# A change to a kernel

A Trainium2 kernel in raw Bass. Each change is traced through the code before it is run; then its result is given, and at the end why.

## The inputs

From the reference program:

~~~python
D_MODEL = 1024
BATCH = 1
SEQ = 512
DEPTH = 1
CTX_LEN = 256
GRID_W = 64
N_MIXERS = 2
EPS = 1e-6
N_MOD = 6
HG_EXPAND = 128
HG_HEADS = D_MODEL // HG_EXPAND
HG_DV = D_MODEL // HG_HEADS
HG_CHUNK = 64
N_HG_PROJ = 5
POOL_WINDOWS = (2, 4, 8, 16)
POOL_GROUPS = len(POOL_WINDOWS)
POOL_GDIM = D_MODEL // POOL_GROUPS
N_EXPERTS = 16
N_EXPERT_GROUPS = 4
EXPERTS_PER_GROUP = N_EXPERTS // N_EXPERT_GROUPS
TOP_K = 2
D_EXPERT = 256
DEPTH_2 = 2
CHUNK = 64
N_CONV_LAYERS = (DEPTH_2 + 1) // 2
N_GDN_LAYERS = DEPTH_2 // 2
CONV_WIDTH = 3
GDN_HEADS = 8
GDN_HEAD_DIM = D_MODEL // GDN_HEADS
GDN_QK_DIM = GDN_HEADS * GDN_HEAD_DIM
GDN_V_DIM = GDN_HEADS * GDN_HEAD_DIM
GDN_CONV_WIDTH = 4
GDN_IN_DIM = 2 * GDN_QK_DIM + 2 * GDN_V_DIM + 2 * GDN_HEADS
N_GROUPS = 8
EXPERTS_PER_GROUP_2 = 8
N_EXPERTS_2 = N_GROUPS * EXPERTS_PER_GROUP_2
D_EXPERT_2 = D_MODEL // 4
D_SHARED = D_MODEL // 2
MOE_BLOCK = 128
NORM_EPS = 1e-6
_drawn_inputs = setup_inputs
def setup_inputs(seed=0):
    out = dict(first_inputs(seed))
    for name, value in second_inputs(seed + 1).items():
        if name != "x":
            out[name + "_2"] = value
    return out
def setup_inputs(seed=0):
    import zlib
    import numpy as np
    out = dict(_drawn_inputs(seed))
    spreads = {}
    factors = {'ctx': 27.267,
     'c_ctx': 6.793,
     'hg_lb_bwd': 2.975,
     'gdn_norm_w_2': 14.11,
     'moe_group_b_2': 5.052,
     'moe_expert_b_2': 5.57,
     'hg_lb_fwd': 4.157}
    for name, (base, spread) in spreads.items():
        noise = np.random.default_rng([zlib.crc32(name.encode()), seed]).standard_normal(out[name].shape)
        drawn = base * np.exp(spread * noise) if base else spread * noise
        out[name] = __import__('jax').numpy.asarray(drawn.astype(out[name].dtype))
    for name, factor in factors.items():
        out[name] = (out[name] * factor).astype(out[name].dtype)
    return out
~~~

## The kernel

This version passes the check below. Parts that the changes do not touch are left out, as marked.

~~~python
F = 1024
NTOK = 512
NCTX = 256
EPS = 1e-6
class Dry:
    def __getattr__(self, name):
        return lambda *a, **k: self
    def __enter__(self):
        return self
    def __exit__(self, *a):
        return False
    def __gt__(self, other):
        return self
class Line:
# ... lines 15 to 27 left out
    def wait_ge(self, *marks):
        for m in marks:
            if m is not None and m[1] > self.passed.get(m[0], 0):
                self.e.wait_ge(m[0], m[1])
                self.passed[m[0]] = m[1]
# ... lines 33 to 56 left out
        before, self.held[i] = self.held.get(i), done
        return i, before
def program(nc, I, out):
# ... lines 60 to 123 left out
    P, V, A, G = (Line(n, sem(n + "_done"), marks) for n in ("pe", "ve", "ac", "gp"))
# ... lines 125 to 132 left out
    def at(*label):
        m = marks.get(label)
        if m is None and not state["dry"]:
            raise KeyError(label)
        return m
# ... lines 138 to 176 left out
    def ts(o, a, s1, s2, op0, op1, *label):
        V.wait_ge(V.here())
        if s2 is None:
# ... lines 180 to 203 left out
    def sel(o, i, pattern, base, cm, *label, op=ALU.is_ge, fillv=0.0):
        G.wait_ge(G.here())
        G.e.affine_select(out=o, in_=i, pattern=pattern, compare_op=op, fill=fillv,
                          base=base, channel_multiplier=cm).then_inc(*G.mark(*label))
# ... lines 208 to 313 left out
        G.e.iota(ioti, pattern=[[1, 128]], base=0, channel_multiplier=0).then_inc(*G.mark())
# ... lines 315 to 838 left out
        before = None
# ... lines 840 to 910 left out
    def transposed2_ve(dst, name, ab_=None, full=None):
        for k in range(9):
            if k < 8 and ab_ is not None and k % 2 == 0:
                V.wait_ge(at("ps", name, k))
                ts(full[:, k, :], bank(name, k), ab_[:, k:k + 1], ab_[:, 8 + k:9 + k], ALU.mult, ALU.add, "ev", name, k)
            if k:
                j = k - 1
                V.wait_ge(at("hi", name, j))
                tt(dst[1][:, j, :], full[:, j, :] if full is not None else bank(name, j), dst[0][:, j, :].bitcast(f32), ALU.subtract,
                   "lo" if full is not None else "ev", name, j)
    def transposed2_ac(dst, name, ab_=None, full=None):
        for k in range(9):
            if k < 8 and ab_ is not None and k % 2:
                A.wait_ge(at("ps", name, k))
                act(full[:, k, :], bank(name, k), ACT.Identity, "ev", name, k, scale=ab_[:, k:k + 1], bias=ab_[:, 8 + k:9 + k])
            if k:
                j = k - 1
                A.wait_ge(at("ps", name, j), at("ev", name, j) if full is not None else None)
                act(dst[0][:, j, :], full[:, j, :] if full is not None else bank(name, j), ACT.Copy, "hi", name, j)
# ... lines 930 to 1000 left out
    def gate_pe():
# ... lines 1002 to 1013 left out
        prep_pe(MO[0])
# ... lines 1015 to 1019 left out
    def gate_ve():
# ... lines 1021 to 1048 left out
        for u in range(2):
# ... lines 1050 to 1056 left out
            prep_ve(MO[0], u)
# ... lines 1058 to 1067 left out
        for u in range(4):
            if u < 2:
                high(("ps", "g", u + 2, 1), "g", u + 2)
            for p in range(2):
                A.wait_ge(at("ps", "g", u, p))
                act(sg[:, 2 * p:2 * p + 2, 256 * u:256 * u + 256], two(bank("g", u, p)), ACT.Silu, "ev", "g", u, p)
            if u == 2:
                row_ac(grow, "g1row")
                turn_gated_ac(0)
                turn_gated_ac(1)
                high(("ps", "wo", 0, 1), "wo", 0)
        turn_gated_ac(2)
        turn_gated_ac(3)
        tables()
        for u in range(3):
            high(("ps", "wo", u + 1, 1), "wo", u + 1)
    def gate_gp():
        G.end("hgrn")
        meet(G, "hgrn")
        row_gp(m1[:, 16:24, 0], view(10240, F), "g1row", at("gts"))
        G.wait_ge(G.here())
        for i, a in enumerate((ABS1[:, 32:48], abn[0][1], abn[1][1])):
            G.e.dma_start(ab_d[i].rearrange("s (k p) -> p s k", p=128), a.rearrange("p (s k) -> p s k", k=8),
                          allow_slow_non_contiguous=True).then_inc(*D("ab_d").next("ab_d"))
        G.wait_ge(at("ab_d"))
        for i, a in enumerate(abm):
            G.e.dma_start(a.rearrange("p (s k) -> p s k", k=8), ab_d[i].rearrange("s (p k) -> p s k", p=128),
                          allow_slow_non_contiguous=True).then_inc(*D("abp").next("ld", "abp"))
    XN, H2T = view(4096, 4, F), view(8192, 8, 512)
    RT0 = 12288
    XG = [view(16384, F), spare[:, 2048:3072]]
    XGT = [view(19456 + 1024 * i, 8, 128) for i in range(2)]
    SG = [view(21504 + 256 * i, 256) for i in range(2)]
    AA = [view(22016 + 256 * i, 256) for i in range(2)]
    AT = [view(22528 + 256 * i, 2, 128) for i in range(2)]
# ... lines 1103 to 1113 stand in the diff
    RTY = view(31816, 64)
    FROW = view(27136, F)
    YG = [view(16384 + 1024 * t, F) for t in range(4)]
    def square(src, c, *label):
        act(DIAG, src, ACT.Square, accum_out=rs[:, c:c + 1])
        rsqrt(rs[:, c:c + 1], F, *label)
    def norm_x(name, t):
        A.wait_ge(at("sq2", name, t))
        act(XN[:, t, :], x[:, t, :], ACT.Copy, "xn", name, t, scale=rs[:, 4 + t:5 + t])
    def norm_mixed_ve(name, t):
        V.wait_ge(at("sq2", name, t))
        ts(XN[:, t, :].rearrange("q (k p) -> q k p", k=8), x[:, t, :].rearrange("q (p k) -> q k p", k=8), rs[:, 4 + t:5 + t], None, ALU.mult, None, "xn", name, t)
    def norm_x_ve(name, t):
        V.wait_ge(at("sq2", name, t))
        ts(XN[:, t, :], x[:, t, :], rs[:, 4 + t:5 + t], None, ALU.mult, None, "xn", name, t)
    def tiles_ve(first, second):
        for i in range(5):
            if i < 4:
                first(i)
            if i:
                second(i - 1)
    def tiles_ac(name, first, after):
        for i in range(6):
            if i < 4:
                first(i)
            if 1 <= i <= 4:
                after(i - 1)
            if i >= 2:
                norm_x(name, i - 2)
    def again_ac(name, t):
        A.wait_ge(at("x", name, t))
        square(x[:, t, :], 4 + t, "sq2", name, t)
    def norm1_ac():
        for t in range(4):
            A.wait_ge(at("x1", t))
            square(x[:, t, :], 4 + t, "sq2", "h", t)
            if t == 3:
                h2T_ac(MO[0], 0)
        for t in range(1, 4):
            h2T_ac(MO[0], t)
    def norm1_ve():
        for t in range(4):
# ... lines 1156 to 1161 left out
            if t == 3:
                h2T_ve(MO[0], 0)
        h2T_ve(MO[0], 1)
        norm_mixed_ve("h", 3)
        for t in (2, 3):
            h2T_ve(MO[0], t)
# ... lines 1168 to 1207 left out
    class Moe:
        def __init__(self, i, before, NE, ab_, weights, shared, gate_col, router):
# ... lines 1210 to 1214 left out
            self.NB = self.NS + self.NV
# ... lines 1216 to 1222 left out
            tmp, NB, NOV = self.tmp, self.NB, self.NOV
# ... lines 1224 to 1238 left out
            if i == 0:
                self.yi = tmp(4, 2).bitcast(i32)
            self.tokf, self.ws = tmp(NB, 4), tmp(NB)
            self.tz, self.idx = tmp(NB), tmp(NB).bitcast(i32)
            self.ei, self.eii, self.nvi = tmp(NOV), tmp(NOV).bitcast(i32), tmp(1).bitcast(i32)
            self.ybuf = [view(o + 1024 * t, F) for t in range(4) for o in (4096, 8192)]
# ... lines 1245 to 1256 left out
    MO = [Moe(0, "h", 16, abm[0], (I["moe_w_gate"][0], I["moe_w_up"][0], I["moe_w_down"][0]), None, m1[:, 40:48, 0], [I["router_w"]])]
    for i in range(2):
        MO.append(Moe(i + 1, "cg"[i], 64, abm[i + 1], (I["moe_w_gate_2"][i], I["moe_w_up_2"][i], I["moe_w_down_2"][i]),
# ... lines 1260 to 1280 left out
    def router_sp(m):
        if m.i:
            S.wait_ge(at("ps", "L", m.i - 1))
        c = 0
        for src in m.router:
            n = src.shape[1]
            S.e.dma_start(m.wr[:, :, c:c + n], src.rearrange("(p k) n -> p k n", p=128), allow_slow_non_contiguous=True).then_inc(*D(f"router{m.i}").next("router", m.i))
            c += n
# ... lines 1289 to 1304 left out
    def done_with(m, n, w):
        return ("ps", "down", m.i, n) if w == 2 else ("ps", "gu", m.i, n, w)
# ... lines 1307 to 1347 left out
            expert_sp(m, turn, n, w, h)
        S.wait_ge(at("xn_d", m.i), at("ps", "h2T", m.i, 3, 1))
        expert_sp(m, slots(9), 1, 0, 2)
        expert_sp(m, slots(10), 1, 0, 3)
        expert_sp(m, slots(14), 1, 1, 0)
        for q in range(2, 4):
            piece_sp(m, q)
        for h in range(1, 4):
            expert_sp(m, turn, 1, 1, h)
    def moe_sp(m, turn):
        if m.shared:
            begin_sp(m, turn)
        else:
            state["slots"][20] = m.after
            moe_load(m, turn, 0, (0, 1))
            moe_load(m, turn, 1, (0, 1))
            state["slots"].update({8: m.after, 9: None, 10: None, 17: ("ps", "L", m.i), 18: ("ps", "L", m.i)})
            S.wait_ge(at("xn_d", m.i), at("ps", "h2T", m.i, 3, 1))
            moe_load(m, slots(9, 10), 0, (2,))
            S.wait_ge(at("xg", m.i, 0))
            moe_load(m, slots(17, 18), 2, (0,))
            moe_load(m, slots(8), 2, (1,), (0,))
            moe_load(m, turn, 2, (1,), (1,))
        for n in range(m.NP):
            if m.shared and 2 <= n <= 5:
                piece_sp(m, n + 2)
            if m.shared and n in (6, 8):
                if n == 6:
                    state["slots"][11] = ("tokf2", m.i)
                else:
                    state["slots"][8] = ("ps", "sh", m.i, 1, 1, 1)
                shared_down_sp(m, n // 8)
            if n > 1 or n and m.shared:
                moe_load(m, turn, n - 1, (2,))
            if (0 if m.shared else 1) < n < m.NP - 1:
# ... lines 1383 to 1390 stand in the diff
                S.wait_ge(at("x", "m2", t))
                S.e.dma_start(out[0, t * 128:(t + 1) * 128, :], x[:, t, :]).then_inc(*D("out").next("out"))
        elif m.shared:
            S.wait_ge(at("ps", "cm", m.i, m.NB - 1, 3, 1))
        else:
            S.wait_ge(at("comb", m.i, 7))
    def turn_pe(m, n):
        turn = state["units"]
        ba, bb = take(turn, "ta", m.i, n), take(turn, "tb", m.i, n)
        P.wait_ge(at("xg", m.i, n))
        for k in range(8):
            i = tr((ba, bb)[k // 4][:, (k % 4) * 128:(k % 4) * 128 + 128], XG[n % 2][:, k * 128:(k + 1) * 128])
        i.then_inc(*P.mark("ps", "turn", m.i, n))
    def gate_up_pe(m, n, between=None):
        turn = state["units"]
        b2 = take(turn, "gu", m.i, n, 0), take(turn, "gu", m.i, n, 1)
        P.wait_ge(at("ev", "ta", m.i, n), at("ev", "tb", m.i, n))
        for w, b in enumerate(b2):
            P.wait_ge(*(at("ld", "m", m.i, n, w, h) for h in range(m.G_)))
            us = [unit("m", m.i, n, w, h) for h in range(m.G_)]
            for k in range(8):
                for h in range(m.G_):
                    i = mm(b[m.hs2[h], 0:256], XGT[n % 2][:, k, m.C * h:m.C * h + m.W], us[h][:, k, :], k == 0, k == 7)
            i.then_inc(*P.mark("ps", "gu", m.i, n, w))
            if between and w == 0:
# ... lines 1416 to 1421 stand in the diff
        P.wait_ge(at("ev", "gu", m.i, n, 1))
        for f in range(2):
            i = tr(b[:, f * 128:(f + 1) * 128], AA[n % 2][:, f * 128:(f + 1) * 128])
        i.then_inc(*P.mark("ps", "hid", m.i, n))
    def down_pe(m, n):
        turn = state["units"]
        b2 = take(turn, "down", m.i, n, 0), take(turn, "down", m.i, n, 1)
        P.wait_ge(at("ev", "hid", m.i, n), *(at("ld", "m", m.i, n, 2, h) for h in range(m.G_)))
        us = [unit("m", m.i, n, 2, h, k=2) for h in range(m.G_)]
        for f, b in enumerate(b2):
            for k in range(2):
                for h in range(m.G_):
                    i = mm(b[m.hs2[h], :], AT[n % 2][:, k, m.hs2[h]], us[h][:, k, f * 512:(f + 1) * 512], k == 0, k == 1)
            i.then_inc(*P.mark(*(("ps", "down", m.i, n) if f else ("ps", "down0", m.i, n))))
    def combine_pe(m, n):
        P.wait_ge(at("W", m.i, n), at("ev", "down", m.i, n, 1))
        for t in range(4):
            for f in range(2):
                b = take(state["units"], "cm", m.i, n, t, f)
                for j in range(2):
                    i = mm(b, WT[:, 128 * t:128 * t + 128], YP[j][:, 512 * f:512 * f + 512], j == 0, j == 1)
                i.then_inc(*P.mark("ps", "cm", m.i, n, t, f))
    def late_pe(b, n, t, f, first, last):
        W, rows_ = LATE_WT[late(n)], LATE_ROWS[late(n)]
        for j in range(2):
            i = mm(b, W[:, 128 * t:128 * t + 128], rows_[j][:, 512 * f:512 * f + 512], first and j == 0, last and j == 1)
        return i
    def combine_extra_pe(m, n):
        P.wait_ge(at("W", m.i, n), at("ev", "down", m.i, n, 1))
        for t in range(4):
# ... lines 1452 to 1458 stand in the diff
            for f in range(2):
                b4[t, f] = take(state["units"], "cm", m.i, z, t, f)
                late_pe(b4[t, f], a, t, f, True, False)
        P.wait_ge(at("ev", "down", m.i, z, 1))
        for t in range(4):
            for f in range(2):
                if t > 1:
                    b4[t, f] = take(state["units"], "cm", m.i, z, t, f)
                    late_pe(b4[t, f], a, t, f, True, False)
                late_pe(b4[t, f], z, t, f, False, True).then_inc(*P.mark("ps", "cm", m.i, z, t, f))
    def shared_pe(m):
        turn = state["side"]
        for p in range(2):
            for w in range(2):
                b2 = [take(turn, "sh", m.i, p, w, f) for f in range(2)]
                for h in range(2):
                    u = unit("sh", m.i, p, w, h, k=4, n=1024)
                    P.wait_ge(at("ld", "sh", m.i, p, w, h))
                    for f, b in enumerate(b2):
                        for k in range(4):
                            P.wait_ge(at("h2", m.i, 4 * h + k))
                            i = mm(b, u[:, k, f * 128:(f + 1) * 128], H2T[:, 4 * h + k, :], h + k == 0, h == 1 and k == 3)
                        if f:
                            i.then_inc(*P.mark("ps", "sh", m.i, p, w, h))
                        yield
        for t in range(4):
            for n in range(2):
                b = take(turn, "sd", m.i, t, n)
                P.wait_ge(at("ld", "sd", m.i, 0), at("ld", "sd", m.i, 1), at("ev", "sh", m.i, 1, 1, 1))
                for k in range(4):
                    i = mm(b, SHA[:, k, t * 128:(t + 1) * 128], unit("sd", m.i, k // 2, k=2)[:, k % 2, n * 512:(n + 1) * 512], k == 0, k == 3)
                i.then_inc(*P.mark("ps", "sd", m.i, t, n))
                yield
    BB = [view(o, 8, 128) for o in (24576, 23552, 23552)]
# ... lines 1493 to 1556 left out
    def moe_pe(m):
# ... lines 1558 to 1570 left out
                logits_pe(m, 0)
                logits_pe(m, 1)
            if t == 1 and m.i == 0:
                logits_turned_pe(m, 0)
        if m.i:
            logits_pe(m, 2)
            logits_pe(m, 3).then_inc(*P.mark("ps", "L", m.i))
        else:
            for t in range(1, 4):
                logits_turned_pe(m, t)
            logits_back_pe(m, some)
        more = shared_pe(m) if m.shared else iter(())
        next(more, None)
        positions_pe(m)
        next(more, None)
        tokens_pe(m, "tok", 0, m.NS)
        for _ in range(2):
            next(more, None)
        if m.i == 0:
            row_pe(DIAG, ("row", m.i), state["side"])
        turn_pe(m, 0)
        for n in range(m.NP):
            early = int(n > 0 and side_steps(n) > 0)
            if m.shared is None and n:
                gate_up_pe(m, n, hidden_between_pe(m, n - 1))
            else:
                gate_up_pe(m, n, more if early else None)
            for _ in range(side_steps(n) - early):
                next(more, None)
            if m.shared and n == 0:
                shares_pe(m, "share", m.NS)
            if m.shared and n:
                hidden_pe(m, n - 1)
            if m.shared is None:
                if n + 1 < m.NP:
                    turn_pe(m, n + 1)
                else:
                    hidden_pe(m, n)
            if n:
                down_pe(m, n - 1)
            if m.shared and n + 1 < m.NP:
                turn_pe(m, n + 1)
            if m.shared and n == m.NP - 1:
                hidden_pe(m, n)
            if m.shared and n:
                combine_pe(m, n - 1)
            if n == 1:
                tokens_pe(m, "tok2", m.NS, m.NB)
                shares_pe(m, "share2", m.NV)
            if n == m.row_at:
                row_pe(DIAG, ("row", m.i), state["side"])
            if n == 6 and m.i == 0:
                row_pe(DIAG, "frow", state["side"])
        count = count_of(m, P)
        down_pe(m, m.NP - 1)
        def one(n):
            turn_pe(m, n)
            if m.shared:
                combine_pe(m, n - 1)
            gate_up_pe(m, n)
            hidden_pe(m, n)
            down_pe(m, n)
            if m.shared is None:
                combine_extra_pe(m, n)
        overflow(m, P, count, one)
        if m.shared:
            combine_pe(m, m.NB - 1)
        else:
            combine_late_pe(m)
    def turn_ve(m, n):
        i, b = n % 2, bank("ta", m.i, n)
        V.wait_ge(at("ps", "turn", m.i, n), at("ps", "gu", m.i, n - 2, 1) if n > 1 else None)
        for k in range(4):
            ts(XGT[i][:, k, :], b[:, k * 128:(k + 1) * 128], m.ab[:, k:k + 1], m.ab[:, 8 + k:9 + k], ALU.mult, ALU.add, "ev", "ta", m.i, n)
    def gate_up_ve(m, n):
        V.wait_ge(at("ps", "gu", m.i, n, 1), at("ev", "gu", m.i, n, 0), at("ps", "hid", m.i, n - 2) if n > 1 else None)
        tt(AA[n % 2].rearrange("s (k p) -> s k p", k=2), SG[n % 2].rearrange("s (p k) -> s k p", k=2),
           bank("gu", m.i, n, 1)[:, 0:256].rearrange("s (p k) -> s k p", k=2), ALU.mult, "ev", "gu", m.i, n, 1)
    def hidden_ve(m, n):
        V.wait_ge(at("ps", "hid", m.i, n), at("ps", "down", m.i, n - 2) if n > 1 else None)
        cp(AT[n % 2], bank("hid", m.i, n)[:, 0:256].rearrange("p (f s) -> p f s", s=128), "ev", "hid", m.i, n)
    def down_ve(m, n):
        if m.shared:
            for f in range(2):
                V.wait_ge(at("ps", "down" if f else "down0", m.i, n), at("hi", "y", m.i, n, f))
                stt(YP[1][:, 512 * f:512 * f + 512], bank("down", m.i, n, f), m.ws[:, n:n + 1], YP[0][:, 512 * f:512 * f + 512].bitcast(f32),
                    ALU.mult, ALU.subtract, "ev", "down", m.i, n, f)
            return
        if n >= LATE:
            hi, lo = LATE_ROWS[late(n)]
            V.wait_ge(at("ps", "frow", 1))
            for f in range(2):
                c = slice(512 * f, 512 * f + 512)
                V.wait_ge(at("ps", "down" if f else "down0", m.i, n))
                tt(DIAG[:, c], bank("down", m.i, n, f), GROW[:, c], ALU.mult, "gy", m.i, n, f)
            for f in range(2):
                c = slice(512 * f, 512 * f + 512)
                V.wait_ge(at("hi", "y", m.i, n, f))
                stt(lo[:, c], DIAG[:, c], m.ws[:, n:n + 1], hi[:, c].bitcast(f32), ALU.mult, ALU.subtract, "ev", "down", m.i, n, f)
            return
        V.wait_ge(at("y", m.i, n - 2) if n > 1 else at("ev", ("row", m.i), 1))
        for f in range(2):
            c = slice(512 * f, 512 * f + 512)
            V.wait_ge(at("ps", "down" if f else "down0", m.i, n))
            tt(YB[n % 2][:, c], bank("down", m.i, n, f), GROW[:, c], ALU.mult, "ev", "down", m.i, n, f)
    def where_ve(m, n):
# ... lines 1677 to 1683 stand in the diff
            o = x[:, t, 512 * f:512 * f + 512]
            V.wait_ge(at("ps", "cm", m.i, n, t, f))
            tt(o, bank("cm", m.i, n, t, f), o, ALU.add, "ev", "cm", m.i, n, t, f)
    def mix_ve(m, t):
        V.wait_ge(at("comb", m.i, 2 * t))
        stt(m.ybuf[2 * t], m.ybuf[2 * t], m.w12[:, t, 0:1], x[:, t, :], ALU.mult, ALU.add)
        V.wait_ge(at("comb", m.i, 2 * t + 1))
        stt(x[:, t, :], m.ybuf[2 * t + 1], m.w12[:, t, 1:2], m.ybuf[2 * t], ALU.mult, ALU.add)
    def combine_ve(m, n, tiles=range(4)):
        for t in tiles:
            for f in range(2):
                o, b = XN[:, t, 512 * f:512 * f + 512], bank("cm", m.i, n, t, f)
                V.wait_ge(at("ps", "cm", m.i, n, t, f))
                if n:
                    tt(o, b, o, ALU.add, "ev", "cm", m.i, n, t, f)
                else:
                    cp(o, b, "ev", "cm", m.i, n, t, f)
    def shared_ve(m):
        for p in range(2):
            for j in range(8):
                if j == 7:
                    for f in range(2):
                        o = SHA[:, 2 * p + f, :]
                        V.wait_ge(at("ps", "sh", m.i, p, 1, 1), at("ev", "sh", m.i, p, 0, f))
                        tt(o, o, bank("sh", m.i, p, 1, f), ALU.mult, "ev", "sh", m.i, p, 1, f)
                yield
        for t in range(4):
            for n in range(2):
                o = XN[:, t, n * 512:(n + 1) * 512]
                V.wait_ge(at("ps", "sd", m.i, t, n))
                stt(o, bank("sd", m.i, t, n), m.sgate[:, t:t + 1], o, ALU.mult, ALU.add, "ev", "sd", m.i, t, n)
                yield
    def steps(n):
        for _ in range(n):
            yield
    BIG = 1024.0
    def first_max(a, n, g, oh, mx, cand, mn=None, label=()):
# ... lines 1721 to 1723 left out
        mn = RTY[:, 0:g] if mn is None else mn
# ... lines 1725 to 1845 left out
    def more_places_ve(m, step):
        NE, NTH, NOV = m.NE, m.NTH, m.NOV
# ... lines 1848 to 1850 left out
            V.wait_ge(at("ps", "tok", m.i))
            big = RTX[:, 1024:1024 + NE * NTH].rearrange("p (e n) -> p e n", n=NTH)
            tt(big, bc(m.cn.unsqueeze(2), NE, NTH), bc(m.th.unsqueeze(1), NE, NTH), ALU.is_gt)
            red(m.nov, big, ALU.add)
            V.wait_ge(V.here())
            V.e.tensor_tensor_scan(m.ove, ones[:, 0:NE], m.nov, 0.0, ALU.mult, ALU.add).then_inc(*V.mark())
            tt(m.ovs, m.ove, m.nov, ALU.subtract)
            cand = RTX[:, 1024:1024 + 8 * NE].rearrange("p (t e) -> p t e", e=NE)
            tt(cand, m.oh, bc(m.ovs.unsqueeze(1), 8, NE), ALU.mult)
            red(f8(m.oo), cand, ALU.add)
        elif step == 1:
            pp, ee, oo, bb, ff = m.pp, m.ee, m.oo, m.bb, m.ff
            big = RTX[:, 1024:1024 + 8 * NTH].rearrange("p (e n) -> p e n", n=NTH)
            tt(big, bc(f8(pp).unsqueeze(2), 8, NTH), bc(m.th.unsqueeze(1), 8, NTH), ALU.is_ge)
            red(f8(bb), big, ALU.add)
            stt(pp, bb, -float(m.C), pp, ALU.mult, ALU.add)
            ts(ff, bb, 1.0, None, ALU.min, None)
            stt(oo, bb, float(NE - 1), oo, ALU.add, ALU.add)
            tt(oo, oo, ee, ALU.subtract)
            tt(oo, oo, ff, ALU.mult)
            tt(ee, ee, oo, ALU.add)
            if m.i == 0:
                stt(m.yi, ee, float(m.C), pp, ALU.mult, ALU.add, "yi", m.i)
            unit_of(m)
            unit_hots(m, m.NS, m.NB)
            cp(m.rr, pp)
            row_hots(m, "ohtok2", m.i)
            shares_ve(m, "share2", m.NV)
        elif step == 2:
            big = RTX[:, 0:NOV * NE].rearrange("p (j e) -> p j e", e=NE)
            V.wait_ge(at("ps", "tok2", m.i))
            share_ve(m, "share2", m.NS, m.NB)
            tt(big, bc(m.ove.unsqueeze(1), NOV, NE), bc(iota[:, 0:NOV].unsqueeze(2), NOV, NE), ALU.is_le)
            red(m.ei, big, ALU.add)
            ts(m.eii, m.ei, float(NE - 1), None, ALU.min, None)
# ... lines 1886 to 1894 stand in the diff
    def moe_ve(m):
        route_ve(m)
        gates_of_ve(m, 0)
        more_places_ve(m, 0)
        more = shared_ve(m) if m.shared else iter(())
        turn_ve(m, 0)
        gates_of_ve(m, 1)
        if m.shared:
            shares_ve(m, "share", m.NS)
            columns_ve(m, 0, m.NS)
            where_ve(m, 0)
            for _ in range(4):
                next(more)
# ... lines 1908 to 1913 stand in the diff
            if m.shared and n == 0:
                share_ve(m, "share", 0, m.NS)
            if m.shared and n:
                hidden_ve(m, n - 1)
            if m.shared is None:
                if n + 1 < m.NP:
# ... lines 1920 to 1927 stand in the diff
                turn_ve(m, n + 1)
            if m.shared and n == m.NP - 1:
                hidden_ve(m, n)
            if m.shared and n:
                combine_ve(m, n - 1)
                where_ve(m, n)
# ... lines 1934 to 1942 stand in the diff
                combine_ve(m, n - 1)
                where_ve(m, n)
            gate_up_ve(m, n)
            hidden_ve(m, n)
            down_ve(m, n)
            if m.shared is None:
                where_late_ve(m, n)
                for t in range(4):
                    late_ve(m, n, t)
        overflow(m, V, count, one)
        if m.shared:
            name = f"m{m.i}"
            def post(t):
                V.wait_ge(at("sq", name, t), at("yg", m.i, t))
                stt(x[:, t, :], YG[t], rs[:, t:t + 1], x[:, t, :], ALU.mult, ALU.add, "x", name, t)
            combine_ve(m, m.NB - 1, (0, 1))
            for t in range(4):
                post(t)
                if t < 2:
                    combine_ve(m, m.NB - 1, (t + 2,))
                if t and m.i == 1:
                    norm_x_ve(name, t - 1)
            if m.i == 1:
                norm_x_ve(name, 3)
            return
        def final(t):
# ... lines 1969 to 1981 stand in the diff
        final(3)
        norm_x_ve("m0", 2)
        norm_x_ve("m0", 3)
    def turn_ac(m, n):
        i, b = n % 2, bank("tb", m.i, n)
        A.wait_ge(at("ps", "turn", m.i, n), at("ps", "gu", m.i, n - 2, 1) if n > 1 else None)
        for k in range(4, 8):
            act(XGT[i][:, k, :], b[:, (k - 4) * 128:(k - 3) * 128], ACT.Identity, "ev", "tb", m.i, n, scale=m.ab[:, k:k + 1], bias=m.ab[:, 8 + k:9 + k])
    def gate_up_ac(m, n):
        A.wait_ge(at("ps", "gu", m.i, n, 0), at("ev", "gu", m.i, n - 2, 1) if n > 1 else None)
        act(SG[n % 2], bank("gu", m.i, n, 0)[:, 0:256], ACT.Silu, "ev", "gu", m.i, n, 0)
    def down_ac(m, n):
        if m.shared:
            for f in range(2):
                A.wait_ge(at("ps", "down" if f else "down0", m.i, n), at("ps", "cm", m.i, n - 1, 3, 1) if n else at("ev", "share", m.i), at("ev", "share2", m.i) if n >= m.NS else None)
                act(YP[0][:, 512 * f:512 * f + 512], bank("down", m.i, n, f), ACT.Copy, "hi", "y", m.i, n, f, scale=m.ws[:, n:n + 1])
# ... lines 1998 to 2004 stand in the diff
                act(hi[:, c], DIAG[:, c], ACT.Copy, "hi", "y", m.i, n, f, scale=m.ws[:, n:n + 1])
            return
        A.wait_ge(at("ev", "down", m.i, n, 1))
        A.e.dma_start(m.y_d[128 * n:128 * n + 128, :], YB[n % 2]).then_inc(*D(f"y{n % 2}").next("y", m.i, n))
    def shared_ac(m):
        for p in range(2):
            for j in range(8):
                if j == 3:
                    for f in range(2):
                        A.wait_ge(at("ps", "sh", m.i, p, 0, 1), at("ps", "gu", m.i, 0, 0))
                        act(SHA[:, 2 * p + f, :], bank("sh", m.i, p, 0, f), ACT.Silu, "ev", "sh", m.i, p, 0, f)
                yield
    def h2T_ac(m, t):
        A.wait_ge(at("xn", m.before, t))
        A.e.dma_start(xn_d[128 * t:128 * t + 128, :], XN[:, t, :]).then_inc(*D(f"xn_d{m.i}").next("xn_d", m.i))
        A.wait_ge(at("ps", "h2T", m.i, t, 1))
        act(H2T[:, 4:8, t * 128:(t + 1) * 128], bank("h2T", m.i, t, 1).rearrange("p (k s) -> p k s", s=128), ACT.Copy, "ev", "h2T", m.i, t, 1)
    def moe_ac(m):
        A.wait_ge(at("ld", "abp"))
        if m.i == 0:
            A.wait_ge(at("ps", "LT", m.i, 3))
            act(m.LT[0:16, :], bank("LT", m.i)[0:16, :], ACT.Copy, "ev", "LT", m.i)
            A.wait_ge(at("ev", "L", m.i))
            act(m.L, m.L, ACT.Exp, "Le", scale=-1.0)
        else:
            A.wait_ge(at("ps", "L", m.i))
            for k in range(8):
                act(H2T[:, k, :], H2T[:, k, :], ACT.Identity, "h2", m.i, k, scale=m.ab[:, k:k + 1], bias=m.ab[:, 8 + k:9 + k])
            A.wait_ge(at("v2", m.i))
            act(m.gl, m.gl, ACT.Exp)
            act(m.sgate, m.sgate, ACT.Exp, scale=-1.0)
            act(m.v12[:, :, 1], m.v12[:, :, 1], ACT.Exp, "v2e", m.i)
        more = shared_ac(m) if m.shared else iter(())
        if m.i == 0:
            row_ac(GROW, ("row", m.i))
        turn_ac(m, 0)
        for n in range(m.NP):
            gate_up_ac(m, n)
            for _ in range(4 * (n == 0) + side_steps(n)):
                next(more, None)
            if n == m.NP - 1:
                for _ in more:
                    pass
                tables()
            if m.shared is None and n + 1 < m.NP:
                turn_ac(m, n + 1)
            if n:
                down_ac(m, n - 1)
            if m.shared and n + 1 < m.NP:
                turn_ac(m, n + 1)
            if n == m.row_at:
                row_ac(GROW, ("row", m.i))
            if n == 6 and m.i == 0:
                row_ac(FROW, "frow")
        count = count_of(m, A)
        down_ac(m, m.NP - 1)
        def one(n):
            turn_ac(m, n)
            gate_up_ac(m, n)
            tables()
            down_ac(m, n)
# ... lines 2066 to 2072 stand in the diff
            for t in range(4):
                if t < 3:
                    first(t + 1)
                again_ac(name, t)
            return
        first(0)
        for t in range(4):
            if t < 3:
                first(t + 1)
            if m.i == 1:
                again_ac(name, t)
    def gather_gp(m, n):
        d = D(f"xg{n % 2}") if n < m.NP else state["over"][m.i][n - m.NS]
        G.wait_ge(at("idx" if n < m.NS else "idx2", m.i), at("xn_d", m.i), at("zx", m.i), at("ps", "turn", m.i, n - 2) if n > 1 else None)
        G.e.indirect_dma_start(
            out=XG[n % 2][0:m.G_ * m.C], out_offset=None, in_=xn_d,
            in_offset=bass.IndirectOffsetOnAxis(ap=m.idx[0:m.G_ * m.C, n:n + 1], axis=0),
            bounds_check=NTOK - 1, oob_is_err=False).then_inc(*d.next("xg", m.i, n))
    def moe_gp(m):
        G.wait_ge(at(*m.after))
        fill(m.M[:, 4:5], 0.0, "mz", m.i)
        for o in XG:
            fill(o, 0.0, "zx", m.i)
        if m.i == 0:
            G.wait_ge(at("sq2", m.before, 3))
            row_gp(m.gate_col, DIAG, ("row", m.i))
        for n in range(m.NP):
            gather_gp(m, n)
            if n == 5 and m.shared:
                G.wait_ge(at("sq2", m.before, 3), at("ps", "gu", m.i, 1, 1))
# ... lines 2103 to 2114 stand in the diff
                    bounds_check=LATE * m.R - 1, oob_is_err=False).then_inc(*state["comb"][i].next("comb", m.i, i))
        count = count_of(m, G)
        overflow(m, G, count, lambda n: gather_gp(m, n))
        if m.shared:
            fill(RTY[:, 0:1], 0.0, "passed", m.i)
            for t in range(4):
                G.wait_ge(at("ev", ("row", m.i), 1), at("ev", "cm", m.i, m.NB - 1, t, 1))
                gtt(YG[t], XN[:, t, :], GROW, ALU.mult, "yg", m.i, t)
    wc = I["conv_in_w_2"][0]
    hc2 = part(18432), part(27136)
    YT = view(12288, 8, 512)
    y2 = part(8192), part(12288)
    CG = [view(16384 + 512 * i, 512) for i in range(2)]
    U = [view(17408 + 512 * i, 512) for i in range(2)]
    cw = lambda i, f: colB[:, 96 + 8 * i + f:97 + 8 * i + f]
    TODO = [(p, s) for p in range(4) for s in (1, 2, 0)]
    def weights_of(ws, mine):
        for n, w in enumerate(ws):
            if n + 1 < len(ws):
                mine(ws[n + 1])
            yield n
    CVS = [("cv", n) for n in range(12)] + [("co", 0)]
    def last_of(w):
        return ("ps", "cv", w[1], 1) if w[0] == "cv" else ("ps", w[0], w[1], 1)
    def conv_sp():
# ... lines 2140 to 2145 stand in the diff
    def conv_pe():
        turn = state["all"]
        transposed2_pe(XN, "c0", turn, "m0")
        for n, (p, s) in enumerate(TODO):
            wp = pair("cv", n)
            P.wait_ge(at("hi", "cv", n), at("lo", "cv", n))
            b2 = take(turn, "cv", n, 0), take(turn, "cv", n, 1)
            for f, b in enumerate(b2):
                c = slice(f * 128, (f + 1) * 128)
                for k in range(8):
                    P.wait_ge(at("hi", "c0", k), at("lo", "c0", k))
                    i = mm3(b, (wp[0][:, k, c], wp[1][:, k, c]), (hc2[0][:, k, :], hc2[1][:, k, :]), k == 0, k == 7)
                i.then_inc(*P.mark("ps", "cv", n, f))
            if n == 0:
                row_pe(DIAG, "c0row", turn)
            if n == 2:
                prep_pe(MO[1])
        for u in range(2):
            gated_pe(y2, "co", u, turn, lambda k: (at("hi", "y2", k), at("lo", "y2", k)))
        gated_tiles_pe(y2, "co", turn, lambda k: (at("hi", "y2", k), at("lo", "y2", k)))
    def conv_ve():
        low("cv", 0)
        transposed2_ve(hc2, "c0", abn[0][0], H2T)
        for n in weights_of(CVS, lambda w: low(*w)):
            if n == 12:
                break
            p, s = TODO[n]
            for f in range(2):
                ft = 2 * p + f
                b, u, y = bank("cv", n, f), U[f], YT[:, ft, :]
                if s == 2:
                    V.wait_ge(at("ps", "cv", n, f), at("ev", "cv", n - 1, f))
                    tt(u, CG[f], b, ALU.mult, "ev", "cv", n, f)
                    ts(y, u, cw(2, ft), None, ALU.mult, None)
                    stt(y[:, 1:512], u[:, 0:511], cw(1, ft), y[:, 1:512], ALU.mult, ALU.add)
# ... lines 2181 to 2186 left out
            if n == 1:
                prep_ve(MO[1], 0)
            if n == 3:
                prep_ve(MO[1], 1)
# ... lines 2191 to 2195 left out
        add_rows_ve("co", "c", MO[1])
    def conv_ac():
        A.wait_ge(at("ps", "down", 0, MO[0].NB - 1))
# ... lines 2199 to 2219 left out
        add_rows_ac("co", "c", MO[1])
# ... lines 2221 to 2287 left out
    def gates_pe():
# ... lines 2289 to 2295 left out
        prep_pe(MO[2])
# ... lines 2297 to 2305 left out
    def gates_first_ve():
        V.wait_ge(at("ps", "cm", 1, MO[1].NB - 1, 3, 1), at("passed", 1), V.here())
# ... lines 2308 to 2312 left out
    def gates_ve():
# ... lines 2314 to 2329 left out
        prep_ve(MO[2], 0)
# ... lines 2331 to 2339 left out
        prep_ve(MO[2], 1)
# ... lines 2341 to 2790 left out
    def chunks_ve():
# ... lines 2792 to 2830 left out
        add_rows_ve("go", "g", MO[2])
    def chunks_ac():
# ... lines 2833 to 2855 left out
        add_rows_ac("go", "g", MO[2])
# ... lines 2857 to 2879 left out
    def sync(e):
        S.begin(e)
        first_sp()
        router_sp(MO[0])
# ... lines 2884 to 2887 left out
        moe_sp(MO[0], slots(SPARE, 20, 4, 5, 6, 7, 0, 1, 2, 3))
        conv_sp()
        moe_sp(MO[1], slots(SPARE, 20, 0, 1, 2, 3, 4, 5, 6, 7))
        gdn_sp()
        moe_sp(MO[2], slots(SPARE, 1, 2, 3, 0, 4, 5, 6, 7, 20))
    def tensor(e):
# ... lines 2894 to 2898 left out
        moe_pe(MO[0])
        conv_pe()
        moe_pe(MO[1])
        heads_pe()
        chunks_pe()
        moe_pe(MO[2])
    def vector(e):
# ... lines 2906 to 2911 left out
        moe_ve(MO[0])
        conv_ve()
        moe_ve(MO[1])
        heads_ve()
        chunks_ve()
        moe_ve(MO[2])
    def scalar(e):
# ... lines 2919 to 2924 left out
        moe_ac(MO[0])
        conv_ac()
        moe_ac(MO[1])
        heads_ac()
        chunks_ac()
        moe_ac(MO[2])
        e.wait_ge(d_sem["out"], 16 * D("out").n)
    def gpsimd(e):
# ... lines 2933 to 2937 left out
        moe_gp(MO[0])
        conv_gp()
        moe_gp(MO[1])
        heads_gp()
        chunks_gp()
        moe_gp(MO[2])
# ... lines 2944 to 2975 left out
~~~

## The check

Each version is built for the chip and then run in the instruction-level simulator with its race detector on. The run must end, and the outputs must be finite and agree with the reference within bounds. A version can fail by a data race, a semaphore race, a deadlock, NaN or inf, wrong values, a read of memory that it has not written, or a refusal by the build. The simulator fills memory that was never written with NaN and refuses most reads of bytes that still belong to an earlier tile.

## Change 1, to the kernel above

~~~diff
--- before.py
+++ after.py
@@ -1103,11 +1103,13 @@
     YB = [view(23040 + 1024 * i, F) for i in range(2)]
     YP = [second[AR0 + 23040][:, 1024 * i:1024 * i + 1024] for i in range(2)]
     WT = second[AR0 + 29184][:, :]
-    LATE = 10
+    LATE = 8
     LATE_ROWS = [YP, *([second[AR0 + o][:, 2048 + 1024 * i:3072 + 1024 * i] for i in range(2)] for o in (12288, 27136))]
     LATE_WT = [second[AR0 + 27136][:, 1024:1536], second[AR0 + 27136][:, 1536:2048], second[AR0 + 30976][:, 256:768]]
     def late(n):
-        return min(n - LATE, 2)
+        return (n + 1) % 2 if n < LATE + 4 else 2
+    def before_late(m, n):
+        return at("ps", "cm", m.i, n - 2 if n < LATE + 4 else n - 1, 3, 1) if n > LATE + 4 or LATE + 1 < n < LATE + 4 else None
     GROW, DIAG = view(25088, F), view(26112, F)
     SHA = view(27136, 4, 512)
     RTX = view(29768, 2048)
@@ -1383,8 +1385,8 @@
                 moe_load(m, turn, n + 1, (0, 1))
         count = count_of(m, S)
         moe_load(m, turn, m.NP - 1, (2,))
-        if m.i < 2:
-            router_sp(MO[m.i + 1])
+        if m.i == 1:
+            router_sp(MO[2])
         overflow(m, S, count, lambda n: moe_load_more(m, turn, n, count), *(state["ring"][i] for i in (*range(8), SPARE, 20, *((8, 11, 13) if m.shared else ()))))
         if m.i == 2:
             for t in range(4):
@@ -1416,6 +1418,8 @@
                 next(between, None)
     def hidden_between_pe(m, n):
         hidden_pe(m, n)
+        if n > LATE:
+            combine_extra_pe(m, n - 1)
         yield
     def hidden_pe(m, n):
         b = take(state["units"], "hid", m.i, n)
@@ -1452,7 +1456,7 @@
             for f in range(2):
                 late_pe(take(state["units"], "cm", m.i, n, t, f), n, t, f, True, True).then_inc(*P.mark("ps", "cm", m.i, n, t, f))
     def combine_late_pe(m):
-        a, z = LATE, LATE + 1
+        a, z = LATE + 2, LATE + 3
         P.wait_ge(at("W", m.i, z), at("ev", "down", m.i, a, 1))
         b4 = {}
         for t in range(2):
@@ -1677,7 +1681,7 @@
         V.wait_ge(at("ps", "cm", m.i, n - 1, 3, 1) if n else None)
         tt(WT.rearrange("p (t s) -> p t s", s=128), bc(iota[:, :].unsqueeze(1), 4, 128), bc(m.tokf[:, n, :].unsqueeze(2), 4, 128), ALU.is_equal, "W", m.i, n)
     def where_late_ve(m, n):
-        V.wait_ge(at("ps", "cm", m.i, n - 1, 3, 1) if n > LATE + 2 else None)
+        V.wait_ge(before_late(m, n))
         tt(LATE_WT[late(n)].rearrange("p (t s) -> p t s", s=128), bc(iota[:, :].unsqueeze(1), 4, 128), bc(m.tokf[:, n, :].unsqueeze(2), 4, 128), ALU.is_equal, "W", m.i, n)
     def late_ve(m, n, t):
         for f in range(2):
@@ -1886,9 +1890,6 @@
             cp(m.nvi, m.ove[:, NE - 1:NE], "ei", m.i)
             index_ve(m, "tok2", m.NS, m.NB, "idx2")
             columns_ve(m, m.NS, m.NB)
-            if m.i == 0:
-                for n in (LATE, LATE + 1):
-                    where_late_ve(m, n)
     def h2T_ve(m, t):
         V.wait_ge(at("ps", "h2T", m.i, t, 0))
         cp(H2T[:, 0:4, t * 128:(t + 1) * 128], bank("h2T", m.i, t, 0).rearrange("p (k s) -> p k s", s=128), "ev", "h2T", m.i, t, 0)
@@ -1908,6 +1909,12 @@
         for n in range(m.NP):
             if m.shared is None and n:
                 hidden_ve(m, n - 1)
+            if m.shared is None and n in (LATE - 2, LATE - 1):
+                where_late_ve(m, n + 2)
+            if m.shared is None and n > LATE + 1:
+                for t in range(4):
+                    late_ve(m, n - 2, t)
+                where_late_ve(m, n)
             gate_up_ve(m, n)
             for _ in range(side_steps(n)):
                 next(more, None)
@@ -1920,8 +1927,6 @@
                     turn_ve(m, n + 1)
                 else:
                     hidden_ve(m, n)
-                    mix_ve(m, 0)
-                    mix_ve(m, 1)
             if n:
                 down_ve(m, n - 1)
             if m.shared and n + 1 < m.NP:
@@ -1934,9 +1939,11 @@
             if n < 2:
                 more_places_ve(m, n + 1)
         count = count_of(m, V)
+        if m.shared is None:
+            mix_ve(m, 0)
         down_ve(m, m.NP - 1)
         if m.shared is None:
-            mix_ve(m, 2)
+            mix_ve(m, 1)
         def one(n):
             turn_ve(m, n)
             if m.shared:
@@ -1969,13 +1976,14 @@
             V.wait_ge(at("sq", "m0", t))
             stt(x[:, t, :], x[:, t, :], rs[:, t:t + 1], FROW, ALU.mult, ALU.mult, "x", "m0", t)
         V.wait_ge(at("ev", "frow", 1))
-        late_ve(m, LATE + 1, 0)
-        late_ve(m, LATE + 1, 1)
+        late_ve(m, LATE + 3, 0)
+        late_ve(m, LATE + 3, 1)
         final(0)
+        mix_ve(m, 2)
+        late_ve(m, LATE + 3, 2)
+        final(1)
         mix_ve(m, 3)
-        late_ve(m, LATE + 1, 2)
-        final(1)
-        late_ve(m, LATE + 1, 3)
+        late_ve(m, LATE + 3, 3)
         norm_x_ve("m0", 0)
         final(2)
         norm_x_ve("m0", 1)
@@ -1998,7 +2006,7 @@
             return
         if n >= LATE:
             hi = LATE_ROWS[late(n)][0]
-            A.wait_ge(at("ev", "share2", m.i), *((at("y", m.i, LATE - 2), at("y", m.i, LATE - 1)) if n == LATE else ()), at("ps", "cm", m.i, n - 1, 3, 1) if n > LATE + 2 else None)
+            A.wait_ge(at("ev", "share2", m.i), *((at("y", m.i, LATE - 2), at("y", m.i, LATE - 1)) if n == LATE + 1 else ()), before_late(m, n))
             for f in range(2):
                 c = slice(512 * f, 512 * f + 512)
                 A.wait_ge(at("gy", m.i, n, f))
@@ -2066,7 +2074,7 @@
         overflow(m, A, count, one)
         name = f"m{m.i}"
         def first(t):
-            A.wait_ge(at("ev", "cm", m.i, m.NB - 1 if m.shared else LATE + 1, t, 1))
+            A.wait_ge(at("ev", "cm", m.i, m.NB - 1 if m.shared else LATE + 3, t, 1))
             square(x[:, t, :] if m.i == 0 else XN[:, t, :], t, "sq", name, t)
         if m.i == 0:
             first(0)
@@ -2103,12 +2111,12 @@
                 row_gp(m.gate_col, DIAG, ("row", m.i))
             if n == 6 and m.i == 0:
                 row_gp(colD[:, 64:72], DIAG, "frow", at("ps", ("row", m.i), 1))
-            if n == 7 and m.i == 0:
+            if 5 <= n <= 8 and m.i == 0:
                 G.wait_ge(at("xn_d", m.i), at("ps", "down", m.i, 0), at("ps", "gu", m.i, 2, 0))
-                for o in m.ybuf:
+                for o in m.ybuf[2 * n - 10:2 * n - 8]:
                     fill(o, 0.0, "yz")
         if m.shared is None:
-            G.wait_ge(at("yi", m.i), at("y", m.i, LATE - 2), at("y", m.i, LATE - 1), at("yz"))
+            G.wait_ge(at("yi", m.i), at("y", m.i, LATE - 2), at("y", m.i, LATE - 1), at("yz"), at("ps", "gu", m.i, LATE + 3, 0))
             for i in range(8):
                 G.e.indirect_dma_start(
                     out=m.ybuf[i], out_offset=None, in_=m.y_d, in_offset=bass.IndirectOffsetOnAxis(ap=m.yi[:, i // 2, i % 2:i % 2 + 1], axis=0),
@@ -2140,6 +2148,8 @@
         turn = slots(0, 1, 2, 3)
         for n, (p, s) in enumerate(TODO):
             load2(turn, cols_of(wc, F * s + 256 * p), "cv", n)
+            if n == 1:
+                router_sp(MO[1])
         for u in range(4):
             load2(turn, cols_of(I["conv_out_w_2"][0], 256 * u), "co", u)
         state["slots"].update({s: ("ps", "co", 3, 1) for s in (4, 5, 6, 7)})
~~~

### Trace

1. The hunks, in order.
- Constants: `LATE` goes from 10 to 8. `late(n)` becomes `(n + 1) % 2` below `LATE + 4`, else 2. `before_late` is new. These touch `LATE_ROWS` and `LATE_WT`.
- `moe_sp`: `router_sp(MO[1])` leaves the tail of the first MoE; only `MO[2]` stays there.
- `hidden_between_pe`: `combine_extra_pe(m, n - 1)` is added when `n > LATE`. It takes eight "cm" PSUM banks from `state["units"]`.
- `combine_late_pe`: the pair becomes units 10 and 11.
- `where_late_ve`: its wait becomes `before_late`.
- `more_places_ve`: the two early `where_late_ve` calls go.
- `moe_ve` loop: `where_late_ve` and `late_ve` are added, `mix_ve` moves, and the tail uses `LATE + 3`.
- `down_ac` and ACT `first`: new waits.
- `moe_gp`: the "yz" fills are spread over n = 5 to 8, with an extra wait before the comb gathers.
- `conv_sp`: `router_sp(MO[1])` after n = 1.

2. Unit counts. For the first MoE, `combine_late_pe` formerly closed units 10 and 11, and overflow units began at the old `late` index 2, so NP is 12. With `LATE = 8`: late(8)=1, late(9)=0, late(10)=1, late(11)=0, late(12 and up)=2. Each unit from 8 to 11 is combined once: 8 and 9 by the new `combine_extra_pe`, 10 and 11 by `combine_late_pe`. Nothing is lost or doubled.

3. Are `LATE_ROWS` reused safely? Row pair 0 is `YP`, at the 23040 offset where `YB` lies, so unit 9 overwrites the YB buffers of units 6 and 7. `down_ac` waits on `at("y", m.i, LATE - 2), at("y", m.i, LATE - 1)` when `n == LATE + 1`, which is 9. The VE write of `lo` follows `("hi","y",9,f)`, so it inherits that wait. Pair 1 lies at columns 14336 to 16384 and is taken by unit 8. Unit 10 waits on cm 8 and unit 11 on cm 9 through `before_late`. Unit 12 uses pair 2 with no wait, and 13 waits on cm 12. This closes.

4. Are `LATE_WT` and `tokf` ready? `where_late_ve(8)` runs at loop n = 6 and `where_late_ve(9)` at n = 7. They write columns 28672 to 29184 and 28160 to 28672. `FROW` ends at 28160, so there is no overlap. `tokf` for `m.NS` onward comes from `columns_ve(m, m.NS, m.NB)` in step 2 of `more_places_ve`, called at n = 1. Sixteen experts at two per unit give NS = 8, so columns 8 to 11 are written. Units 10 and 11 get W after `before_late` and after `late_ve` of the preceding user. Closed.

5. Is the y path consistent? Units 0 to 7 go to `y_d`; the comb gathers bound at `LATE * m.R - 1`. Tokens in later units leave the zero of `ybuf`, which "yz" wrote. The fills cover slices 0:2, 2:4, 4:6 and 6:8 for n = 5, 6, 7, 8: all eight. They wait on "xn_d", down 0 and gu 2. This closes.

6. Order of `x` updates on VE. Loop n = 10 adds cm 8 and loop n = 11 adds cm 9; `mix_ve(0)` and `mix_ve(1)` follow the loop. `mix_ve(2)` precedes `late_ve(LATE + 3, 2)`, and `mix_ve(3)` precedes `late_ve(LATE + 3, 3)`. ACT's `first(t)` waits on `("ev","cm",m.i,LATE + 3,t,1)`, which comes after each mix. Closed.

7. Router move. The router-weight buffer was formerly filled before the conv phase began and had to survive until use, so a later write inside conv meets no other writer in between. `router_sp` waits only on `("ps","L",0)`, long past. In `conv_sp` it comes before the n = 2 load, so no conv product is needed for it. Closed.

8. PE at loop n = 10. `gate_up_pe(m, 10, hidden_between_pe(m, 9))` first executes
`b2 = take(turn, "gu", m.i, n, 0), take(turn, "gu", m.i, n, 1)`.
Both banks are reserved before any matmul. After w = 0, `next(between, None)` runs `hidden_pe(m, 9)`, one further take, then `combine_extra_pe(m, 8)`, since 9 > 8. That makes eight takes of the same `state["units"]`, one per (t, f). Only after that does w = 1 write the second gu bank.

9. Does the combine wrap onto the reserved bank? The printed tail of the allocator is `before, self.held[i] = self.held.get(i), done` and `return i, before`: taking a bank returns the mark that frees its last holder. The selection line is left out; the calls `slots(0, 1, 2, 3)` and `turn` indicate a cyclic order. The Trainium skill gives PSUM eight banks of 2 KiB per partition, and a cm matmul writes 512 fp32 columns, a full bank. The pool therefore has at most eight.

With U = 8, numbered by take: gu0 = 0, gu1 = 1, hid = 2, cm = 3, 4, 5, 6, 7, 0, 1, 2. The seventh cm, (t = 3, f = 0), falls on gu1's bank.
With U = 6: cm = 3, 4, 5, 0, 1, ..., so the fifth cm, (t = 2, f = 0), falls there. `combine_late_pe` pre-takes exactly four banks while the two down banks of z are still held, which suits six.

10. What frees that bank? The holder is `("gu", 0, 10, 1)`, freed by `("ev","gu",0,10,1)`. That mark is made in `gate_up_ve(m, 10)`, which waits on `at("ps", "gu", m.i, n, 1)`. PE issues that only in the w = 1 trip, after `next(between, None)` returns. So PE waits in the combine for an evacuation of a product that it issues later in its own stream.

11. Could VE release it some other way? VE at n = 10 runs `hidden_ve(9)`, then `late_ve(m, 8, t)` for t = 0 to 3, then `where_late_ve(10)`, then `gate_up_ve(10)`. `late_ve(8, t)` waits on `("ps","cm",0,8,t,f)` for every t. It blocks at the cm that PE cannot start, before `gate_up_ve` is reached. The circle has two closings. Bank gu0 is no obstacle: `gate_up_ac(10)` evacuates it after `("ps","gu",10,0)`, already issued.

12. Does the two-pass mark scheme catch it? `at` returns the mark from the dry pass, so a wait on a mark that depends on what the waiting engine issues later is legal to build and is emitted as a wait that cannot pass. Earlier uses in the first MoE put only one take (hid) between the two gu trips, never enough to wrap. In `one(n)`, `combine_extra_pe` follows `gate_up_pe` and `down_pe` whole, so it never sees a reserved, unwritten bank.

13. Other waits. The comb gathers wait on `("ps","gu",0,11,0)`, which is satisfiable on its own, but PE stops at n = 10 first. `combine_extra_pe(8)` also needs W 8 and `ev down 8`, from VE loops 6 and 9, both available.

14. Weighing. Buffers, indices, weights and the router move close. The one fault found is the eight-bank combine placed between the reservation and the writing of gu1's bank. Under cyclic allocation over at most eight banks it wraps on every schedule at unit 10 of the first MoE. The remaining doubt is the unprinted selection line. The forecast is that PE and VE wait on each other and the run does not end.

Verdict before the run: it deadlocks (chance of passing: 14 in 100).

### Result

The version deadlocked.

~~~text
DeadlockException: Deadlock detected!
simulate(): machine quiescent with 21 timeline(s) still parked — deadlock:
  Core 0: PE waits for DVE, DVE waits for PE.
  The program has branches, so an instruction said to be still to come may never run.
  Core 0: PE is stuck at I-10781 (Matmult, kernel.py:162): ve_done (Sem101) is 698 and must be >= 704. DVE I-24269 (TensorTensor, kernel.py:176) would add 1, but comes 1 instruction after I-24268, where DVE is stuck; 1671 more instructions would add to it.
  Core 0: DVE is stuck at I-24268 (EventSemaphore, just before kernel.py:
~~~

## Trying a fix

Steps 8 to 11 found this. PE waits for `ve_done` 704 while VE stands at 698: four `late_ve(8, t)` adds (t = 2, 3), `where_late_ve(10)` and `gate_up_ve(10)` make six, matching step 9's six-bank case. `gate_up_ve` must precede `late_ve`, and the combine is put after both gate products.

~~~diff
--- before.py
+++ after.py
@@ -1419,6 +1419,4 @@
     def hidden_between_pe(m, n):
         hidden_pe(m, n)
-        if n > LATE:
-            combine_extra_pe(m, n - 1)
         yield
     def hidden_pe(m, n):
@@ -1598,4 +1596,6 @@
             if m.shared is None and n:
                 gate_up_pe(m, n, hidden_between_pe(m, n - 1))
+                if n > LATE + 1:
+                    combine_extra_pe(m, n - 2)
             else:
                 gate_up_pe(m, n, more if early else None)
@@ -1912,9 +1912,9 @@
             if m.shared is None and n in (LATE - 2, LATE - 1):
                 where_late_ve(m, n + 2)
+            gate_up_ve(m, n)
             if m.shared is None and n > LATE + 1:
                 for t in range(4):
                     late_ve(m, n - 2, t)
                 where_late_ve(m, n)
-            gate_up_ve(m, n)
             for _ in range(side_steps(n)):
                 next(more, None)
~~~

PE now issues both gate products before the combines of units 8 and 9, and VE evacuates the second product before it waits for any combine. With six banks in turn, every reuse waits for an earlier step of VE or ACT, and `where_late_ve` still follows the combine whose weights it replaces. The deadlock should go. The remaining risk is a race that it hid, at the moved `router_sp(MO[1])` or the earlier late rows, whose neighbours are partly unprinted. Chance of passing: 77 in 100.

The patched version passed the check.

The run confirms that the patch cures the deadlock in the simulator; the patched version was not run on a chip. It gives up the combine placed between the two gate products. "`gate_up_ve` must precede `late_ve`" is too wide: on the six-bank reading, which guesses at left-out lines, the calls for t = 0 and 1 could come first. The hunks were not tested singly, and no other printed place needs the same mend.

## Why change 1 failed

A stream cannot wait for an evacuation whose producer it issues later; this comes from the order of the code. Before the change, in the first MoE, only the one take of `hidden_pe` stood between the two gate products, and no `late_ve` stood ahead of `gate_up_ve` in the loop. Moving only one side should leave a circle (not run). A chip would likely hang too (not run): the Trainium skill's page on hangs lists an unsatisfiable set of waits as a cause.

The trace in hindsight. Steps 8 to 11 decided it, and they hold. The message narrows the doubt in step 9 between eight and six banks: it fits the fifth combine take, (t = 2, f = 0), hence likely six. Step 9 rested on a left-out selection line and a guess of cyclic order. Step 2 (NP), step 4 (two experts per unit) and step 7 (address of the router weights) also leaned on left-out lines. The patched version supports the closings of steps 3 to 7, since it keeps those hunks, apart from moving the loop's `late_ve` and `where_late_ve` calls within the same trip.

To carry over. When work that takes PSUM banks is inserted between the reservation and the last use of another bank in the same rotating pool, count the takes and, if they wrap onto a held bank, check that the product whose evacuation frees it has already been issued. Check the evacuating engine's order against it as well.
